# A change to a kernel

A Trainium2 kernel in Tile. Each change is traced through the code before it is run; then its result is given, and at the end why.

## The inputs

From the reference program:

~~~python
D_MODEL = 1024
BATCH = 1
SEQ = 256
DEPTH = 2
GRID_W = 64
CTX_LEN = 256
N_MIXERS = 4
Q_BLOCK = 128
ROPE_BASE = 10000.0
EPS = 1e-6
ADA_CHUNKS = 6
RET_HEADS = 4
RET_DK = D_MODEL // RET_HEADS
RET_DV = 2 * RET_DK
RET_CHUNK = 128
DIFF_HEADS = 8
DIFF_DH = D_MODEL // (2 * DIFF_HEADS)
DIFF_DV = 2 * DIFF_DH
NA_HEADS = 16
NA_DH = D_MODEL // NA_HEADS
NA_WIN_H = 8
NA_WIN_W = 16
MLA_HEADS = 16
MLA_Q_RANK = 256
MLA_KV_RANK = 128
MLA_NOPE = 64
MLA_ROPE = 32
MLA_V = 64
MLA_QK = MLA_NOPE + MLA_ROPE
FFN_HIDDEN = -(-8 * D_MODEL // (3 * 256)) * 256
HEAD_DIM = 64
ROT_DIM = HEAD_DIM // 4
ROPE_THETA = 500000.0
A_Q_HEADS = 8
A_KV_HEADS = 2
A_WINDOW = 128
B_GROUPS = ((128, 1), (512, 4), (2048, 16))
N_B_GROUPS = 3
B_HEADS_PER_GROUP = 4
D_FF = 4 * D_MODEL
PLE_DIM = 256
N_BRANCHES = 2
LN_EPS = 1e-5
DEEPNORM_ALPHA = (2 * DEPTH) ** 0.25
DEEPNORM_BETA = (8 * DEPTH) ** -0.25
A_Q_W = A_Q_HEADS * HEAD_DIM
A_KV_W = A_KV_HEADS * HEAD_DIM
B_W = B_HEADS * HEAD_DIM
def setup_inputs(seed=0):
    out = dict(first_inputs(seed))
    for name, value in second_inputs(seed + 1).items():
        if name != "x":
            out[name + "_2"] = value
    return out
def setup_inputs(seed=0):
    import zlib
    import numpy as np
    out = dict(_drawn_inputs(seed))
    spreads = {}
    factors = {'ret_norm_g': 8.0,
     'diff_q_norm_g': 8.0,
     'diff_k_norm_g': 8.0,
     'diff_lambda': 8.0,
     'diff_subln_g': 28.014,
     'b_gate_2': 8.0,
     'a_sink_2': 59.026,
     'w_branch_a_2': 3.319,
     'w_branch_b_2': 4.367,
     'b_ple_gate_2': 5.841}
    for name, (base, spread) in spreads.items():
        noise = np.random.default_rng([zlib.crc32(name.encode()), seed]).standard_normal(out[name].shape)
        drawn = base * np.exp(spread * noise) if base else spread * noise
        out[name] = __import__('jax').numpy.asarray(drawn.astype(out[name].dtype))
    for name, factor in factors.items():
        out[name] = (out[name] * factor).astype(out[name].dtype)
    return out
~~~

## The kernel

This version passes the check below. Parts that the changes do not touch are left out, as marked.

~~~python
import math
from contextlib import ExitStack
import concourse.bass as bass
import concourse.tile as tile
from concourse import bass_isa, mybir
from concourse._compat import with_exitstack
F32 = mybir.dt.float32
F32R = mybir.dt.float32r
BF16 = mybir.dt.bfloat16
AF = mybir.ActivationFunctionType
OP = mybir.AluOpType
AX = mybir.AxisListType
PSUM = bass.MemoryType.PSUM
D = 1024
RMS_EPS = 1e-6
LN_EPS = 1e-5
ALPHA = 4.0 ** 0.25
FFN = 2816
DFF = 4096
LAMBDA_INIT = 0.8 - 0.6 * math.exp(-0.3)
class Act:
    def __init__(self, hi, lo):
        self.hi, self.lo = hi, lo
@with_exitstack
def tile_blocks(ctx: ExitStack, tc: tile.TileContext, a, out, stop=None):
    nc = tc.nc
    pe, act, dve, pool = nc.tensor, nc.scalar, nc.vector, nc.gpsimd
    wp = ctx.enter_context(tc.tile_pool(name="weights", bufs=1))
    st = ctx.enter_context(tc.tile_pool(name="state", bufs=1))
    tp = ctx.enter_context(tc.tile_pool(name="temps", bufs=1))
    dr = ctx.enter_context(tc.tile_pool(name="dram", bufs=1, space=bass.MemoryType.DRAM))
    pp = ctx.enter_context(tc.tile_pool(name="psum", bufs=4, space=PSUM))
    SIZES = {"C0": 1024, "C1": 512, "P8": 2048, "P4": 1024, "D4": 1024, "G0": 1024, "G1": 1024}
# ... lines 34 to 37 left out
    def slot(tag, dt=F32R):
        return st.tile([128, SIZES[tag]], dt, tag=tag, name=tag)
    def t2(dt=F32):
        return tp.tile([128, 512], dt, tag="t2", name="t2", bufs=4)
    def tiny(n):
        if n > 8:
            return tp.tile([128, 16], F32, tag="tw", name="tw", bufs=2)[:, 0:n]
        return tp.tile([128, 8], F32, tag="ti", name="ti", bufs=20)[:, 0:n]
    def acc(rows=128, cols=512):
        return pp.tile([128, 512], F32, tag="acc", name="acc")[:rows, :cols]
    def sc(rows=128, cols=512):
        return pp.tile([128, 512], F32, tag="sc", name="sc", bufs=2)[:rows, :cols]
    def tr(cols=512):
        return pp.tile([128, 512], F32, tag="tr", name="tr", bufs=2)[:, :cols]
    def ta():
        return tp.tile([128, 512], F32, tag="ta", name="ta", bufs=4)
    def f(ap):
        return ap.bitcast(F32)
    def mm3(ps, lh, ll, rh, rl, start, stop):
        pe.matmul(ps, lh, rl, start=start, stop=False)
        pe.matmul(ps, lh, rh, start=False, stop=False)
        pe.matmul(ps, ll, rh, start=False, stop=stop)
    mhalf = st.tile([128, 8], F32, name="mhalf")
    pool.memset(mhalf, -0.5)
    act.activation(tiny(8), mhalf, AF.Tanh)
    cst = st.tile([128, 192], F32, name="cst")
    act.dma_start(cst, a["cst"])
    vec = st.tile([128, 224], F32, name="vec")
    nc.sync.dma_start(vec, a["vec"])
    row = st.tile([128, 280], F32, name="row")
    ident = cst[:, 0:128]
# ... lines 69 to 71 left out
    adab = vec[:, 16:112].rearrange("p (l c k) -> p l c k", l=2, c=6)
# ... lines 73 to 75 left out
    decay, qg, kg = row[:, 0:8], row[:, 8:72], row[:, 72:136]
    subg, sink = row[:, 136:264], row[:, 264:280]
# ... lines 78 to 85 left out
    def warm(n):
        z = slot("P4", F32)
        dve.memset(z[:, 0:512], 0.0)
        p = pp.tile([128, 512], F32, tag="acc", name="acc")
        for i in range(n):
            pe.matmul(p, z[:, 0:128], z[:, 0:512], start=True, stop=True)
    warm(5)
    def rsqrt(src, n, scale, eps):
        v = tiny(8)[:, :n]
        dve.tensor_scalar(v, src, scale, eps, op0=OP.mult, op1=OP.add)
        r = tiny(8)[:, :n]
        pool.tensor_tensor(r, v, mhalf[:, :n], op=OP.pow)
        return r
    def split(src, hi, lo):
        act.activation(hi, src, AF.Copy)
        dve.tensor_sub(lo, src, f(hi))
    def raw_units(src, kc, n):
        step = 1024 // n
        for k0 in range(0, kc, step):
            kk = min(step, kc - k0)
            r = wp.tile([128, 1024], F32, tag="raw", name="raw", bufs=3)[:, :kk * n]
            piece = src[:, k0:k0 + kk]
            if len(piece.shape) == 4:
                rv = r.rearrange("p (k s n) -> p k s n", k=kk, s=piece.shape[2])
                for i in range(piece.shape[2]):
                    nc.sync.dma_start(rv[:, :, i], piece[:, :, i])
            else:
                nc.sync.dma_start(r.rearrange("p (k n) -> p k n", n=n), piece)
            yield k0, kk, r
    bg, pace = [], [0.0, 120]
    def background(name, rate, jobs):
        bg.extend((name, rate, j) for j in jobs)
    def step():
        while bg:
            try:
                with tc.high_priority(offset=-pace[1]):
                    next(bg[0][2])
                return
            except StopIteration:
                bg.pop(0)
    def require(name):
        while any(b[0] == name for b in bg):
            step()
    def split_unit(r, n):
        h = wp.tile([128, 1024], F32R, tag="wh", name="wh", bufs=4)[:, :n]
        l = wp.tile([128, 1024], F32R, tag="wl", name="wl", bufs=4)[:, :n]
        split(r, h, l)
        return h, l
    def units(src, kc, n):
        for k0, kk, r in raw_units(src, kc, n):
            pace[0] = pace[0] + bg[0][1] if bg else 0.0
            while pace[0] >= 1:
                pace[0] -= 1
                step()
            h, l = split_unit(r, kk * n)
            hv, lv = h.rearrange("p (k n) -> p k n", n=n), l.rearrange("p (k n) -> p k n", n=n)
            yield k0, kk, hv, lv
    def rows_view(w):
        return w.rearrange("(k p) n -> p k n", p=128)
    def proj_tok(src, kc, tiles, n=512, t_outer=0):
        ps = [acc(cols=n) for _ in tiles]
        held = []
        for k0, kk, h, l in units(src, kc, n):
# ... lines 149 to 160 left out
    def run(g):
        r = None
        for r in g:
            pass
        return r
    def proj_feat(src, kc, n, x, t0, t1):
        ps = [acc(cols=t1 - t0) for _ in range(n // 128)]
        for k0, kk, h, l in units(src, kc, n):
            for i, p in enumerate(ps):
                for k in range(kk):
                    kg_ = k0 + k
                    w = slice(i * 128, (i + 1) * 128)
                    xh, xl = x.hi(kg_, t0, t1), x.lo(kg_, t0, t1)
                    mm3(p, h[:, k, w], l[:, k, w], xh, xl, kg_ == 0, kg_ == kc - 1)
        return ps
# ... lines 176 to 189 left out
    def ln_stats(xt):
        bs = tiny(12).rearrange("p (a b) -> p a b", a=2)
        for hf in range(2):
            dve.bn_stats(bs[:, hf], xt[:, hf * 512:(hf + 1) * 512])
        mv = tiny(2)
        dve.bn_aggr(mv, bs)
        return mv[:, 0:1], rsqrt(mv[:, 1:2], 1, 1.0, LN_EPS)
    def ln_rows(xt):
        mean, r = ln_stats(xt)
        nb = tiny(1)
        dve.scalar_tensor_tensor(nb, mean, -1.0, r, op0=OP.mult, op1=OP.mult)
        x0, x1 = xt[:, 0:512], xt[:, 512:1024]
        act.activation(x1, x1, AF.Identity, scale=r, bias=nb)
        dve.tensor_scalar(x0, x0, mean, r, op0=OP.subtract, op1=OP.mult)
        return [x0, x1]
    def turn(xn, c):
        ps = tr()
        for i in range(2):
            for t in range(2):
                o = ((c + i) % 4) * 128
                pe.transpose(ps[:, i * 256 + t * 128:i * 256 + t * 128 + 128], xn[t][(c + i) // 4][:, o:o + 128], ident)
        return ps.rearrange("p (c t) -> p c t", c=2)
    def affine(src, c, hi, lo, sc, sh):
        v = t2().rearrange("p (c t) -> p c t", c=2)
        act.activation(v[:, 0], src[:, 0], AF.Identity, scale=sc(c), bias=sh(c))
        dve.tensor_scalar(v[:, 1], src[:, 1], sc(c + 1), sh(c + 1), op0=OP.mult, op1=OP.add)
        split(v, hi, lo)
# ... lines 217 to 230 left out
    def proj_last(src, kc, tiles, epi, feat):
        ps = [[acc(), acc()] for _ in tiles] if len(tiles) == 2 else None
        assert ps or kc == 4
        def cols(k0, k1, n):
            return units(src[:, k0:k1, n * 512:(n + 1) * 512], k1 - k0, 512)
# ... lines 236 to 241 left out
        held = [list(cols(kc - 4, kc, n)) for n in range(2)]
        for t, (x, t0) in enumerate(tiles):
# ... lines 244 to 251 left out
            epi(t, p)
    def act256(hi, lo):
        hv, lv = hi.rearrange("p (c t) -> p c t", t=256), lo.rearrange("p (c t) -> p c t", t=256)
        x = Act(lambda k, a_, b_: hv[:, k, a_:b_], lambda k, a_, b_: lv[:, k, a_:b_])
        x.hv, x.lv = hv, lv
        x.quad = lambda k, col, hi: (hv if hi else lv)[:, k:k + 4, col:col + 128]
        return x
    def to_feat(s, hi, lo):
        pt = tr()
        for i in range(4):
            pe.transpose(pt[:, i * 128:(i + 1) * 128], s[:, i * 128:(i + 1) * 128], ident)
        split(pt.rearrange("p (c t) -> p c t", c=4), hi, lo)
    mods = [st.tile([128, 6, 8, 2], F32, name=f"mods{l}") for l in range(2)]
    tc_ = tiny(16)
    act.activation(tc_, cT, AF.Tanh, scale=0.5)
    sT = st.tile([128, 16], F32, name="sT")
    dve.scalar_tensor_tensor(sT, tc_, 1.0, cT, op0=OP.add, op1=OP.mult)
    dve.tensor_scalar(sT, sT, 0.5, None, op0=OP.mult)
    sTv = sT.rearrange("p (k s) -> p k s", s=2)
    sTh, sTl = [st.tile([128, 16], F32R, name=n_) for n_ in ("sTh", "sTl")]
    split(sT, sTh, sTl)
    sThv, sTlv = [t.rearrange("p (k s) -> p k s", s=2) for t in (sTh, sTl)]
    def ada_load(q):
        w = []
        for c in range(2):
            t = slot((("A2", "A3"), ("A4", "A5"), ("A6", "P8"), ("A2", "A3"))[q][c], F32).rearrange("p (k n) -> p k n", k=8)
            for k in (0, 4):
                nc.sync.dma_start(t[:, k:k + 4], rows_view(a["ada_w"][0])[:, k:k + 4, c * D + q * 256:c * D + q * 256 + 256])
            w.append(t)
        return w
    def ada_first(q, w):
        for c in range(2):
            ps = sc(rows=2, cols=256)
            for k0 in (0, 4):
                h, l = split_unit(w[c][:, k0:k0 + 4].rearrange("p k n -> p (k n)"), 1024)
                hv, lv = [t.rearrange("p (k n) -> p k n", n=256) for t in (h, l)]
                for k in range(4):
                    mm3(ps, sThv[:, k0 + k], sTlv[:, k0 + k], hv[:, k], lv[:, k], k0 + k == 0, k0 + k == 7)
            s = t2()[0:2, 0:256]
            act.activation(s, ps, AF.Copy)
            pt = tr(cols=4).rearrange("p (k s) -> p k s", s=2)
            for k in range(2):
                pe.transpose(pt[:, k], s[:, k * 128:(k + 1) * 128], ident[0:2, 0:2])
            dve.scalar_tensor_tensor(mods[0][:, c, q * 2:q * 2 + 2], pt, float(c),
                                     adab[:, 0, c, q * 2:q * 2 + 2].unsqueeze(2).to_broadcast([128, 2, 2]),
                                     op0=OP.add, op1=OP.add)
    def ada_cols(l, c, n, streams, gates=None, scratch=None):
        ac = [tp.tile([128, 256], F32, tag="ad", name="ad", bufs=2) for _ in streams]
        lo = c * D + n * 256
        if gates:
            for s in streams:
                nc.sync.dma_start(gates[s][:, n * 256:(n + 1) * 256], a["ada_b"][l, lo:lo + 256].partition_broadcast(128))
        for k0 in range(0, 8, 2):
            r = wp.tile([128, 512], F32, tag="rb", name="rb", bufs=2)
            rv = r.rearrange("p (k n) -> p k n", n=256)
            nc.sync.dma_start(rv, rows_view(a["ada_w"][l])[:, k0:k0 + 2, lo:lo + 256])
            for k in range(2):
                for s in streams:
                    w = sTv[:, k0 + k, s:s + 1]
                    if k0 + k == 0:
                        dve.tensor_scalar(ac[s], rv[:, k], w, None, op0=OP.mult)
                    else:
                        dve.scalar_tensor_tensor(ac[s], rv[:, k], w, ac[s], op0=OP.mult, op1=OP.add)
            yield
        for s in streams:
            rt = tp.tile([128, 256], F32, tag="ar", name="ar", bufs=1)
            pool.partition_all_reduce(rt, ac[s], 128, bass_isa.ReduceOp.add)
            if scratch is not None:
                nc.sync.dma_start(scratch[:, n * 256:(n + 1) * 256], rt[0:1])
                continue
            if gates:
                g = gates[s][:, n * 256:(n + 1) * 256]
                dve.tensor_add(g, g, rt)
                continue
            rv = rt.rearrange("p (k n) -> p k n", n=128)
            dve.tensor_tensor(rv, rv, ident.unsqueeze(1).to_broadcast([128, 2, 128]), op=OP.mult)
            m = tp.tile([128, 2], F32, tag="tb", name="tb", bufs=2)
            dve.tensor_reduce(m, rv, AX.X, OP.add)
            dve.scalar_tensor_tensor(mods[l][:, c, n * 2:n * 2 + 2, s], m, 1.0 if c in (1, 4) else 0.0,
                                     adab[:, l, c, n * 2:n * 2 + 2], op0=OP.add, op1=OP.add)
    def mod_fns(l, c, s):
        return (lambda k: mods[l][:, c + 1, k, s:s + 1]), (lambda k: mods[l][:, c, k, s:s + 1])
    def modulator(l, c, xs, acts):
        norm = {}
        def epi(t):
            norm[t] = rms_rows(xs[t])
        def feat(t):
            x, col, s = acts(t)
            feat_tile(norm[t], col, x, *mod_fns(l, c, s))
        return epi, feat
    def gated(xt, ps, gate, n):
        cs = slice(n * 512, (n + 1) * 512)
        t = t2()
        dve.tensor_tensor(t, ps, gate[:, cs], op=OP.mult)
        dve.tensor_add(xt[:, cs], xt[:, cs], t)
    ropeR_c = cb0[:, 0:512].rearrange("p (t d) -> p t d", t=2)
    ropeR_s = cb0[:, 512:1024].rearrange("p (t d) -> p t d", t=2)
    def act512(hh, hl):
        hv, lv = [[t.rearrange("p (c t) -> p c t", t=512) for t in ts] for ts in (hh, hl)]
        x = Act(lambda k, p, q: hv[k // 4][:, k % 4, p:q], lambda k, p, q: lv[k // 4][:, k % 4, p:q])
        x.pair = lambda k, col, hi: (hv if hi else lv)[k // 4][:, k % 4:k % 4 + 2, col:col + 256]
        x.quad = lambda k, col, hi: (hv if hi else lv)[k // 4][:, 0:4, col:col + 128]
        return x
# ... lines 355 to 384 left out
    log_gamma = st.tile([128, 8], F32, name="log_gamma")
    dve.tensor_scalar(log_gamma, decay, 0.0, None, op0=OP.min)
    dve.scalar_tensor_tensor(log_gamma, lg_p, -2.0, log_gamma, op0=OP.mult, op1=OP.add)
    ret_gh = st.tile([128, 16], F32, name="ret_gh")
    dve.tensor_scalar(ret_gh, ret_g, 0.5, None, op0=OP.mult)
    lg256, lg_neg = [st.tile([128, 8], F32, name=n_) for n_ in ("lg256", "lg_neg")]
    dve.tensor_scalar(lg256, log_gamma, 256.0, None, op0=OP.mult)
    dve.tensor_scalar(lg_neg, log_gamma, -1.0, None, op0=OP.mult)
    def mod_first(q):
        for s in range(2):
            sc, sh = mod_fns(0, 0, s)
            for k in (2 * q,):
                affine(xT[s][:, k:k + 2], k, h0.pair(k, s * 256, True), h0.pair(k, s * 256, False), sc, sh)
# ... lines 398 to 401 left out
    def ret_qk_src(h):
        return wqk[:, :, :, h * 256:(h + 1) * 256]
    def ret_decay(h):
        dt = slot("D4", F32).rearrange("p (j i) -> p j i", j=2)
        lf, lb = log_gamma[:, h:h + 1], log_gamma[:, 4 + h:5 + h]
        v2 = lambda t: t.rearrange("p (j i) -> p j i", j=2)
        u, v = t2(), t2()
        act.activation(u, cb1, AF.Exp, scale=lf, bias=lg256[:, h:h + 1])
        act.activation(v, cb1, AF.Exp, scale=lg_neg[:, 4 + h:5 + h], bias=lg256[:, 4 + h:5 + h])
        dve.tensor_tensor(dt[:, :, 0:256], v2(u), v2(v), op=OP.add)
        u, v = t2(), t2()
        dve.tensor_scalar(u, cb1, 0.0, lf, op0=OP.max, op1=OP.mult)
        dve.tensor_scalar(v, cb1, 0.0, lg_neg[:, 4 + h:5 + h], op0=OP.min, op1=OP.mult)
        dve.tensor_add(u, u, v)
        act.activation(dt[:, :, 256:512], v2(u), AF.Exp)
        for j in range(2):
            dg = dt[:, j, 256 + j * 128:384 + j * 128]
            dve.tensor_add(dg, dg, ident)
        return dt
# ... lines 421 to 439 left out
    def ret_in(h, g=None):
        qk, qkl = slot("A0"), slot("A1")
        qkv, qklv = [t.rearrange("p (c t) -> p c t", t=512) for t in (qk, qkl)]
        ret_qk(g or proj_tok(ret_qk_src(h), 8, tok4), qkv, qklv)
        vh, vl = [slot(t).rearrange("p (t d) -> p t d", t=4) for t in ("A2", "A3")]
        ps = run(proj_tok(wr[:, :, 2048 + h * 512:2560 + h * 512], 8, tok4))
        for t in range(4):
            split(ps[t], vh[:, t], vl[:, t])
        return qkv, qklv, vh, vl
# ... lines 449 to 463 left out
    def ret_gate(h):
        sg = slot("A6", F32).rearrange("p (c t) -> p c t", c=4)
        ps = proj_feat(wr[:, :, 4096 + h * 512:4608 + h * 512], 8, 512, h0, 0, 512)
        for c in range(4):
            th = t2()
            act.activation(th, ps[c], AF.Tanh, scale=0.5)
            dve.scalar_tensor_tensor(th, th, 1.0, ps[c], op0=OP.add, op1=OP.mult)
            act.activation(sg[:, c], th, AF.Copy, scale=ret_gh[:, h * 4 + c:h * 4 + c + 1])
        return sg
    def ret_av(loc, cro, vh, vl, sg, place):
# ... lines 474 to 505 left out
        return Act(lambda k, p, q: zv[:, k, p:q], lambda k, p, q: zlv[:, k, p:q])
    def ret_out(h, z, gates):
        xs = x_lat + x_ctx
        for n in range(2):
            src = wro[:, h * 4:h * 4 + 4, n * 512:(n + 1) * 512]
            ps = run(proj_tok(src, 4, [(z, t * 128) for t in range(4)]))
            for t in range(4):
                gated(xs[t], ps[t], gates[t // 2], n)
    first = proj_tok(ret_qk_src(0), 8, tok4)
    ada_first(0, w_first[0])
    for q in range(4):
# ... lines 517 to 520 left out
        mod_first(q)
        next(first)
        if q == 1:
            nc.sync.dma_start(cb1, a["ret_cst"][:, 0:512])
            nc.sync.dma_start(cb0, a["ret_cst"][:, 512:1536])
    gates = [slot("G0", F32), slot("G1", F32)]
    background("gate", 1, [ada_cols(0, 2, n, (0, 1), gates) for n in range(4)])
    background("ffn", 0.8, [ada_cols(0, c, n, (0, 1)) for c in (3, 4) for n in range(4)])
    pend = None
    for h in range(4):
        dt = ret_decay(h)
        qk, qkl, vh, vl = ret_in(h, first if h == 0 else None)
        loc, cro = ret_scores(qk, qkl, dt)
        if pend:
            require("gate")
        if pend and h < 3:
            ret_out(h - 1, pend, gates)
        sg = ret_gate(h)
        z = ret_av(loc, cro, vh, vl, sg, ("A0", "A1") if h == 3 else ("A4", "A5"))
        if h == 3:
            ret_out(2, pend, gates)
        pend = z
    require("ffn")
    x_all = x_lat + x_ctx
    h1 = act512([slot("H0"), slot("H1")], [slot("H2"), slot("H3")])
    epi, feat = modulator(0, 3, x_all, lambda t: (h1, t, t // 2))
    def gated_all(xs, gates, epi):
        def f_(t, ps):
            for n in range(2):
                gated(xs[t], ps[n], gates[t // 2], n)
            epi(t)
        return f_
    proj_last(wro[:, 12:16], 4, [(pend, t * 128) for t in range(4)], gated_all(x_all, gates, epi), feat)
    feat(3)
    def done(name, xs):
        if stop != name:
            return False
        for t, x in enumerate(xs):
            nc.sync.dma_start(out[t * 128:(t + 1) * 128], x)
        return True
    if done("ret", x_all):
        return
    def swiglu(l, x, ntok, cols, places, xs, gates, first_split, ends):
        w1, w2 = rows_view(a["ffn_w_in"][l]), rows_view(a["ffn_w_out"][l])
        per = 2048 // ntok
        nt = ntok // 128
        for part, (c0, c1) in enumerate(cols):
            hid = [None] * (c1 - c0)
            for c in range(c0, c1, 2):
                spans = [(0, ntok)]
                if first_split and c < 2 * first_split:
                    spans = [(0, ntok // 2), (ntok // 2, ntok)]
                if (c - c0) % per == 0:
                    th, tl = [slot(p).rearrange("p (c t) -> p c t", t=ntok) for p in places[(c - c0) // per]]
                held = [[(k0, kk, h, lo) for k0, kk, h, lo in units(w1[:, :, o + c * 128:o + c * 128 + 256], 8, 256)]
                        for o in (0, FFN)]
                for s in range(2):
                    i = (c - c0) % per + s
                    hid[c - c0 + s] = (th, tl, i)
                for p, q in spans:
                    ps = [[acc(cols=q - p) for _ in range(2)] for _ in range(2)]
                    for g in range(2):
                        for k0, kk, h, lo in held[g]:
                            for s in range(2):
                                w = slice(s * 128, s * 128 + 128)
                                for k in range(kk):
                                    mm3(ps[g][s], h[:, k, w], lo[:, k, w], x.hi(k0 + k, p, q), x.lo(k0 + k, p, q),
                                        k0 + k == 0, k0 + k == 7)
                    for s in range(2):
                        i = (c - c0) % per + s
                        u = t2()[:, 0:q - p]
                        act.activation(u, ps[0][s], AF.Tanh, scale=0.5)
                        dve.scalar_tensor_tensor(u, u, 1.0, ps[0][s], op0=OP.add, op1=OP.mult)
                        dve.scalar_tensor_tensor(u, u, 0.5, ps[1][s], op0=OP.mult, op1=OP.mult)
                        split(u, th[:, i, p:q], tl[:, i, p:q])
            require("gate")
            hx = Act(lambda k, p, q, hid=hid: hid[k][0][:, hid[k][2], p:q], lambda k, p, q, hid=hid: hid[k][1][:, hid[k][2], p:q])
            tiles = [(hx, t * 128) for t in range(nt)]
            last = part == len(cols) - 1
            if not last or nt > 2:
                c1_ = c1 - 4 if last else c1
                for n in range(2):
                    ps = run(proj_tok(w2[:, c0:c1_, n * 512:(n + 1) * 512], c1_ - c0, tiles))
                    for t in range(nt):
                        gated(xs[t], ps[t], gates[t // 2], n)
            if last:
                if nt > 2:
                    k_ = c1 - c0 - 4
                    hx = Act(lambda k, p, q, hx=hx: hx.hi(k + k_, p, q), lambda k, p, q, hx=hx: hx.lo(k + k_, p, q))
                    tiles, c0 = [(hx, t * 128) for t in range(nt)], c1 - 4
                epi, feat = ends()
                proj_last(w2[:, c0:c1], c1 - c0, tiles, gated_all(xs, gates, epi), feat)
                return feat
    gates = [slot("G0", F32), slot("G1", F32)]
    scratch = dr.tile([1, D], F32, name="gate_row")
    background("gate", 1, [ada_cols(0, 5, n, (0, 1), gates) for n in range(4)])
    background("mods", 1.3, [ada_cols(1, c, n, (0, 1)) for c in (0, 1) for n in range(4)])
    background("mods", 1.3, [ada_cols(1, 2, n, (0,), scratch=scratch) for n in range(4)])
    background("mods", 1.3, [ada_cols(1, c, n, (0,)) for c in (3, 4) for n in range(4)])
    hl1, hc1 = [None] * 2
    def l1_in():
        nonlocal hl1, hc1
        require("mods")
        hl1, hc1 = act256(slot("H0"), slot("H1")), act256(slot("H2"), slot("H3"))
        return modulator(1, 0, x_all, lambda t: ((hl1, hc1)[t // 2], t % 2, t // 2))
    feat = swiglu(0, h1, 512, [(0, 12), (12, 22)], [("A0", "A1"), ("A2", "A3"), ("A4", "A5")], x_all, gates, 1, l1_in)
    if done("L0", x_all):
        return
    lamv = tp.tile([128, 256], F32, tag="ad", name="ad", bufs=2)[:, 0:256]
    pool.dma_start(lamv, a["lam"].partition_broadcast(128))
    ropeD = tp.tile([128, 256], F32, tag="ar", name="ar", bufs=1)[:, 0:256]
    pool.dma_start(ropeD, a["diff_cst"])
    ropeD_c, ropeD_s = [ropeD[:, i * 128:(i + 1) * 128].rearrange("p (t d) -> p t d", t=2) for i in range(2)]
    prod = tp.tile([128, 256], F32, tag="ad", name="ad", bufs=2)[:, 0:128].rearrange("p (a d) -> p a d", a=2)
    lv = lamv.rearrange("p (a b d) -> p a b d", a=2, b=2)
    dve.tensor_tensor(prod, lv[:, :, 0], lv[:, :, 1], op=OP.mult)
    lsum = tiny(2)
    dve.tensor_reduce(lsum, prod, AX.X, OP.add)
    lexp = tiny(2)
    act.activation(lexp, lsum, AF.Exp)
    nlam = st.tile([128, 1], F32, name="nlam")
    dve.tensor_sub(nlam, lexp[:, 1:2], lexp[:, 0:1])
    dve.tensor_scalar(nlam, nlam, -LAMBDA_INIT, None, op0=OP.add)
    dve.tensor_scalar(subg, subg, 1.0 - LAMBDA_INIT, None, op0=OP.mult)
    def gain_tables(g, scale, tabs):
        gs = tp.tile([128, 256], F32, tag="ad", name="ad", bufs=2)[:, 0:64]
        dve.tensor_scalar(gs, g, scale, None, op0=OP.mult)
        dve.tensor_tensor(tabs[:, 0], ropeD_c, gs.unsqueeze(1).to_broadcast([128, 2, 64]), op=OP.mult)
        v = tabs[:, 1].rearrange("p t (r q d) -> p t r q d", r=2, q=2)
        c = ropeD_s.rearrange("p t (r q d) -> p t r q d", r=2, q=2)
        g4 = gs.rearrange("p (r q d) -> p r q d", r=2, q=2)
        for t in range(2):
            for q in range(2):
                dve.tensor_tensor(v[:, t, :, q], c[:, t, :, q], g4[:, :, 1 - q], op=OP.mult)
        return tabs
    tabs = slot("C1", F32).rearrange("p (i s t d) -> p i s t d", i=2, s=2, t=2)
    qtab = gain_tables(qg, 0.125, tabs[:, 0])
    ktab = gain_tables(kg, 1.0, tabs[:, 1])
    feat(3)
    wd = rows_view(a["diff_w_in"][0])
    tok2 = [(hl1, 0), (hl1, 128)]
    tokd = tok2 + [(hc1, 0), (hc1, 128)]
    def head_norm(ps, tab, t):
        u, v = t2(), t2()
        g3 = lambda x: x.rearrange("p (h d) -> p h d", h=8)
        act.activation(u, ps, AF.Square)
        ss = tiny(8)
        dve.tensor_reduce(ss, g3(u), AX.X, OP.add)
        r = rsqrt(ss, 8, 1.0 / 64, RMS_EPS)
        dve.tensor_tensor(g3(v), g3(ps), r.unsqueeze(2).to_broadcast([128, 8, 64]), op=OP.mult)
        if t is None:
            dve.tensor_tensor(g3(u), g3(v), kg.unsqueeze(1).to_broadcast([128, 8, 64]), op=OP.mult)
            return u
        w = t2()
        v5, w5 = [x.rearrange("p (h r q d) -> p h r q d", h=8, r=2, q=2) for x in (v, w)]
        s5 = tab[:, 1, t].rearrange("p (r q d) -> p r q d", r=2, q=2)
# ... lines 677 to 683 left out
    gates = [slot("G0", F32)]
# ... lines 685 to 691 left out
    def diff_q(n):
        for ps in proj_tok(wd[:, :, n * 512:(n + 1) * 512], 8, tok2):
            yield
        for t in range(2):
            tk = slice(t * 128, (t + 1) * 128)
            to_feat(head_norm(ps[t], qtab, t), qh[:, n * 4:n * 4 + 4, tk], ql[:, n * 4:n * 4 + 4, tk])
# ... lines 698 to 780 left out
    def weave(main, other, every=1):
        r, i = None, 0
        for r in main:
            i += 1
            if i % every == 0:
                next(other, None)
        return r
    run(diff_q(0))
# ... lines 789 to 792 left out
    kv1 = weave(diff_kv(1, ("A6", "P8"), ("A2", "A3")), att)
    run(att)
    o1 = [slot(t)[:, 0:1024].rearrange("p (h t) -> p h t", h=4) for t in ("H2", "H3")]
    att = diff_attend(1, kv1, *o1)
    od = Act(lambda k, p, q: (o0, o1)[k // 4][0][:, k % 4, p:q], lambda k, p, q: (o0, o1)[k // 4][1][:, k % 4, p:q])
    wdo = rows_view(a["diff_w_out"][0])
    epi, feat = modulator(1, 3, x_lat, lambda t: (h2, t, 0))
    epi = gated_all(x_lat, gates, epi)
    def diff_out():
        ps = [[acc() for _ in range(2)] for _ in range(2)]
        for half in range(2):
            held = []
            for n in range(2):
                for k0, kk, h, l in units(wdo[:, half * 4:half * 4 + 4, n * 512:(n + 1) * 512], 4, 512):
                    yield
                    held.append((n, half * 4 + k0, kk, h, l))
                    if not half:
                        for t in range(2):
                            out_mm(ps, t, held)
                        held = []
            if half:
                for t in range(2):
                    out_mm(ps, t, held)
                    if t:
                        feat(0)
                    epi(t, ps[t])
    def out_mm(ps, t, held):
        tk = (t * 128, t * 128 + 128)
        for n, k0, kk, h, l in held:
            for k in range(kk):
                mm3(ps[t][n], od.hi(k0 + k, *tk), od.lo(k0 + k, *tk), h[:, k], l[:, k], k0 + k == 0, k0 + k == 7)
    h2 = act256(slot("H0"), slot("H1"))
    g = diff_out()
    for i in range(9):
        next(att, None)
        if i % 2 == 0 and i < 8:
            next(g)
    run(att)
    run(g)
    feat(1)
    if done("diff", x_lat):
        return
    gates = [slot("G0", F32)]
    background("gate", 0.5, [ada_cols(1, 5, n, (0,), gates) for n in range(4)])
    hm = None
    def l2_in():
        nonlocal hm
        hm = act256(slot("H2"), slot("H3"))
        return (lambda t: None), (lambda t: feat_tile([x_lat[t][:, 0:512], x_lat[t][:, 512:1024]], t, hm))
    feat = swiglu(1, h2, 256, [(0, 22)], [("A0", "A3"), ("A1", "A4"), ("A2", "A5")], x_lat, gates, 0, l2_in)
    feat(1)
    if done("L1", x_lat):
        return
    m0, m1 = slot("C0", F32), slot("C1", F32)
    pool.dma_start(m0, a["masks"][:, 0:1024])
    pool.dma_start(m1, a["masks"][:, 1024:1536])
    mask_a = m0[:, 0:512].rearrange("p (t k) -> p t k", t=2)
    mask_b = [m0[:, 512:1024].rearrange("p (t k) -> p t k", t=2),
              m1[:, 0:256].unsqueeze(1).to_broadcast([128, 2, 256]),
              m1[:, 256:512].unsqueeze(1).to_broadcast([128, 2, 256])]
    gbh = st.tile([128, 2, 16], F32, name="gbh")
    dve.tensor_scalar(gbh, gate_b, 0.5, None, op0=OP.mult)
    xs = x_lat
    def gain(l, i):
        g, b = slot("X2", F32), slot("X3", F32)
        names = (("ln1_g_2", "ln1_b_2"), ("ln2_g_2", "ln2_b_2"))[i // 2]
        pool.dma_start(g, a[names[0]][l].partition_broadcast(128))
        pool.dma_start(b, a[names[1]][l].partition_broadcast(128))
        return g, b
    def post_norm(l, i, late=-150):
        g, b = gain(l, i)
        with tc.high_priority(offset=late):
            for t in range(2):
                dve.tensor_tensor(xs[t], xs[t], g, op=OP.mult)
                dve.tensor_add(xs[t], xs[t], b)
    for l in range(2):
# ... lines 869 to 875 left out
        for t in va_t + vb_t:
            pool.memset(f(t), 0.0)
        def va(kt, hl, kvh, odd):
            o = hl * 320 + kvh * 128 + (0 if odd else 64)
            return va_t[kt][:, o:o + 128]
        def vb_place(pair, arr):
            if pair < 4:
                return vb_t[pair // 2], arr * 384 + (pair % 2) * 192
            if pair == 4:
                return vb_t[2], arr * 192
            return vb_t[arr // 2], 1536 + (arr % 2) * 192
        def vb(kt, hl, head):
            t, o = vb_place(head // 2, kt * 2 + hl)
            o += (head % 2) * 64
            return t[:, o:o + 128]
        def rope(s, c0, nh, t):
            x = s[:, c0:c0 + nh * 64].rearrange("p (h d) -> p h d", d=64)
            uv = tp.tile([128, 256], F32, tag="ad", name="ad", bufs=2)
            u, v = [uv[:, i * 128:i * 128 + nh * 16].rearrange("p (h d) -> p h d", d=16) for i in range(2)]
            dve.tensor_tensor(u, x[:, :, 0:16], rope2_c[:, t].unsqueeze(1).to_broadcast([128, nh, 16]), op=OP.mult)
            for q in range(2):
                dve.tensor_tensor(v[:, :, q * 8:q * 8 + 8], x[:, :, 8 - q * 8:16 - q * 8],
                                   rope2_s[:, t, q * 8:q * 8 + 8].unsqueeze(1).to_broadcast([128, nh, 8]), op=OP.mult)
            dve.tensor_add(x[:, :, 0:16], u, v)
        def pairs_to_feat(srcs, npairs, dst, p0):
            for p in range(0, npairs, 2):
                m = min(2, npairs - p)
                ps = tr(cols=m * 256)
                for i in range(m):
                    for t in range(2):
                        pe.transpose(ps[:, i * 256 + t * 128:i * 256 + t * 128 + 128],
                                     srcs[t][:, (p + i) * 128:(p + i + 1) * 128], ident)
                split(ps.rearrange("p (c t) -> p c t", c=m), dst[0][:, p0 + p:p0 + p + m], dst[1][:, p0 + p:p0 + p + m])
        def v_split(ps, views):
            for src, hi, lo in views:
                split(src, hi, lo)
        def qkv(nb):
            for ps in proj_tok(wi[:, :, nb * 512:(nb + 1) * 512], 8, tokm):
# ... lines 914 to 965 left out
        def scores(q, k, base, qp, kp, mask, mx):
            s = ta().rearrange("p (t k) -> p t k", t=2)
            pr = slice(base, base + 64)
            for t in range(2):
                ps = sc(cols=256)
                tk = slice(t * 128, t * 128 + 128)
                mm3(ps, q[0][pr, qp, tk], q[1][pr, qp, tk], k[0][pr, kp], k[1][pr, kp], True, True)
                dve.tensor_tensor_reduce(out=s[:, t], in0=ps, in1=mask[:, t], scale=1.0, scalar=-3e38, op0=OP.add,
                                         op1=OP.max, accum_out=mx[:, t:t + 1])
            return s
        def probs_to_feat(s, hi, lo):
            ps = tr()
            for k in range(2):
                for t in range(2):
                    pe.transpose(ps[:, k * 256 + t * 128:k * 256 + t * 128 + 128], s[:, t, k * 128:k * 128 + 128], ident)
            split(ps, hi, lo)
# ... lines 982 to 985 left out
        def place():
            i = probs[0]
            probs[0] += 1
            if i % 2 == 0:
                probs[1] = slot(("H0", "H1")[(i // 2) % 2]).rearrange("p (u l n) -> p u l n", u=2, l=2)
            return probs[1][:, i % 2]
        def weigh(s, r, ps, v, first, last):
            dve.tensor_scalar(s[:, 0], s[:, 0], r[:, 0:1], None, op0=OP.mult)
            act.activation(s[:, 1], s[:, 1], AF.Copy, scale=r[:, 1:2])
            pt = place()
            probs_to_feat(s, pt[:, 0], pt[:, 1])
            for kt in range(2):
                ks = slice(kt * 256, kt * 256 + 256)
                mm3(ps, v(kt, 0), v(kt, 1), pt[:, 0, ks], pt[:, 1, ks], first and kt == 0, last and kt == 1)
        def attend_a():
            out = [None]
            def start(h):
                mx = tiny(2)
                return h, scores(qka, qka, (h % 2) * 64, h // 2, 4 + h // 4, mask_a, mx), mx
# ... lines 1005 to 1031 left out
            def start(n, g, mx):
                head = 4 * g + n
                return scores(qb, kb, (head % 2) * 64, head // 2, head // 2, mask_b[g], mx[:, g])
            def soft(ss, mx):
                nm = tiny(2)
                dve.tensor_reduce(nm, mx.rearrange("p g t -> p t g"), AX.X, OP.max, negate=True)
                sm = tiny(6).rearrange("p (g t) -> p g t", g=3)
                for g in range(3):
                    for t in range(2):
                        act.activation(ss[g][:, t], ss[g][:, t], AF.Exp, bias=nm[:, t:t + 1], accum_out=sm[:, g, t:t + 1])
                sd = tiny(2)
                dve.tensor_reduce(sd, sm.rearrange("p g t -> p t g"), AX.X, OP.add)
                r = tiny(2)
                dve.reciprocal(r, sd)
                return r
# ... lines 1047 to 1106 left out
        def epi(t, ps):
            for n in range(2):
                x = xs[t][:, n * 512:(n + 1) * 512]
                dve.scalar_tensor_tensor(x, x, ALPHA, ps[n], op0=OP.mult, op1=OP.add)
            rows[t] = ln_rows(xs[t])
        def feat(t):
            feat_tile(rows[t], t, hp, lambda c: lnv[:, l, 0, c:c + 1], lambda c: lnv[:, l, 1, c:c + 1])
# ... lines 1114 to 1176 left out
        def feat(t):
            if l == 0:
                feat_tile(rows[t], t, hm, lambda c: lnv[:, 0, 2, c:c + 1], lambda c: lnv[:, 0, 3, c:c + 1])
# ... lines 1180 to 1195 left out
    def feat(v):
        return v.reshape(-1, v.shape[-1] // 128, 128).transpose(2, 0, 1)
# ... lines 1198 to 1205 left out
    def rope2d(d):
        half, qt = d // 2, d // 4
        inv = np.power(f32(10000.0), -np.arange(qt, dtype=f32) / f32(qt)).astype(f32)
        cs, sn = [], []
        for p in (pos // 64, pos % 64):
            ang = (p.astype(f32)[:, None] * inv[None, :]).astype(f32).astype(np.float64)
            cs += [np.cos(ang), np.cos(ang)]
            sn += [-np.sin(ang), np.sin(ang)]
        return [tiles(np.concatenate(v, axis=1).astype(f32)) for v in (cs, sn)]
    def tiles(m):
        return m.reshape(2, 128, -1).transpose(1, 0, 2).reshape(128, -1)
# ... lines 1217 to 1230 left out
_OUTS = [((1, 256, 1024), 'float32')]
def kernel(**inputs):
# ... lines 1233 to 1239 left out
    for name, arr in _layouts(inputs).items():
        arrays[f"in_{name}_dram"] = arr
        aps[name] = nc.dram_tensor(f"in_{name}_dram", arr.shape, _mybir.dt.from_np(arr.dtype), kind="ExternalInput").ap()
    out = nc.dram_tensor("out_0_dram", (256, 1024), _mybir.dt.float32, kind="ExternalOutput").ap()
# ... lines 1244 to 1248 left out
~~~

## The check

Each version is built for the chip and then run in the instruction-level simulator with its race detector on. The run must end, and the outputs must be finite and agree with the reference within bounds. A version can fail by a data race, a semaphore race, a deadlock, NaN or inf, wrong values, a read of memory that it has not written, or a refusal by the build. The simulator fills memory that was never written with NaN and refuses most reads of bytes that still belong to an earlier tile. Tile gives a tile its slot at its first write; tiles of one tag take their slots in the order in which the code first writes them, while other ready work may be reordered; a deadlock over slots is found when the kernel is built. The race detector takes semaphore waits and drains, with what follows from them, as order. Queue order serves between TensorE's matmuls and transposes, except in the row-tile case below; on another engine it does not order a compute instruction's write after an earlier compute instruction's read, whatever the distance. It also counts as data races, when nothing orders them, two engines on one PSUM bank and 32-partition quadrant, reads included; two matmuls from different row tiles of one tiling mode into one bank and quadrant; and two Pool instructions in which different Q7 cores both read or both write the same 16 partitions, the cores being counted from each operand's start partition. A wait on an engine's compute instruction covers its earlier compute instructions. Most reads of SBUF or PSUM bytes last written under another tensor's name are refused, padding included.

## Change 1, to the kernel above

~~~diff
--- before.py
+++ after.py
@@ -112,14 +112,13 @@
             else:
                 nc.sync.dma_start(r.rearrange("p (k n) -> p k n", n=n), piece)
             yield k0, kk, r
-    bg, pace = [], [0.0, 120]
+    bg, pace = [], [0.0]
     def background(name, rate, jobs):
         bg.extend((name, rate, j) for j in jobs)
     def step():
         while bg:
             try:
-                with tc.high_priority(offset=-pace[1]):
-                    next(bg[0][2])
+                next(bg[0][2])
                 return
             except StopIteration:
                 bg.pop(0)
@@ -296,39 +295,38 @@
                                      adab[:, 0, c, q * 2:q * 2 + 2].unsqueeze(2).to_broadcast([128, 2, 2]),
                                      op0=OP.add, op1=OP.add)
     def ada_cols(l, c, n, streams, gates=None, scratch=None):
-        ac = [tp.tile([128, 256], F32, tag="ad", name="ad", bufs=2) for _ in streams]
-        lo = c * D + n * 256
+        ac = [tp.tile([128, 512], F32, tag="ad", name="ad", bufs=2) for _ in streams]
+        lo, cs = c * D + n * 512, slice(n * 512, (n + 1) * 512)
         if gates:
             for s in streams:
-                nc.sync.dma_start(gates[s][:, n * 256:(n + 1) * 256], a["ada_b"][l, lo:lo + 256].partition_broadcast(128))
-        for k0 in range(0, 8, 2):
+                nc.sync.dma_start(gates[s][:, cs], a["ada_b"][l, lo:lo + 512].partition_broadcast(128))
+        for k in range(8):
             r = wp.tile([128, 512], F32, tag="rb", name="rb", bufs=2)
-            rv = r.rearrange("p (k n) -> p k n", n=256)
-            nc.sync.dma_start(rv, rows_view(a["ada_w"][l])[:, k0:k0 + 2, lo:lo + 256])
-            for k in range(2):
-                for s in streams:
-                    w = sTv[:, k0 + k, s:s + 1]
-                    if k0 + k == 0:
-                        dve.tensor_scalar(ac[s], rv[:, k], w, None, op0=OP.mult)
-                    else:
-                        dve.scalar_tensor_tensor(ac[s], rv[:, k], w, ac[s], op0=OP.mult, op1=OP.add)
+            nc.sync.dma_start(r, a["ada_w"][l, k * 128:(k + 1) * 128, lo:lo + 512])
+            for s in streams:
+                w = sTv[:, k, s:s + 1]
+                if k == 0:
+                    dve.tensor_scalar(ac[s], r, w, None, op0=OP.mult)
+                else:
+                    dve.scalar_tensor_tensor(ac[s], r, w, ac[s], op0=OP.mult, op1=OP.add)
             yield
         for s in streams:
-            rt = tp.tile([128, 256], F32, tag="ar", name="ar", bufs=1)
-            pool.partition_all_reduce(rt, ac[s], 128, bass_isa.ReduceOp.add)
-            if scratch is not None:
-                nc.sync.dma_start(scratch[:, n * 256:(n + 1) * 256], rt[0:1])
-                continue
-            if gates:
-                g = gates[s][:, n * 256:(n + 1) * 256]
-                dve.tensor_add(g, g, rt)
-                continue
-            rv = rt.rearrange("p (k n) -> p k n", n=128)
-            dve.tensor_tensor(rv, rv, ident.unsqueeze(1).to_broadcast([128, 2, 128]), op=OP.mult)
-            m = tp.tile([128, 2], F32, tag="tb", name="tb", bufs=2)
-            dve.tensor_reduce(m, rv, AX.X, OP.add)
-            dve.scalar_tensor_tensor(mods[l][:, c, n * 2:n * 2 + 2, s], m, 1.0 if c in (1, 4) else 0.0,
-                                     adab[:, l, c, n * 2:n * 2 + 2], op0=OP.add, op1=OP.add)
+            for h in range(2):
+                cs = slice(n * 512 + h * 256, n * 512 + h * 256 + 256)
+                rt = tp.tile([128, 256], F32, tag="ar", name="ar", bufs=1)
+                pool.partition_all_reduce(rt, ac[s][:, h * 256:h * 256 + 256], 128, bass_isa.ReduceOp.add)
+                if scratch is not None:
+                    nc.sync.dma_start(scratch[:, cs], rt[0:1])
+                elif gates:
+                    dve.tensor_add(gates[s][:, cs], gates[s][:, cs], rt)
+                else:
+                    rv = rt.rearrange("p (k n) -> p k n", n=128)
+                    dve.tensor_tensor(rv, rv, ident.unsqueeze(1).to_broadcast([128, 2, 128]), op=OP.mult)
+                    m = tp.tile([128, 2], F32, tag="tb", name="tb", bufs=2)
+                    dve.tensor_reduce(m, rv, AX.X, OP.add)
+                    j = n * 4 + h * 2
+                    dve.scalar_tensor_tensor(mods[l][:, c, j:j + 2, s], m, 1.0 if c in (1, 4) else 0.0,
+                                             adab[:, l, c, j:j + 2], op0=OP.add, op1=OP.add)
     def mod_fns(l, c, s):
         return (lambda k: mods[l][:, c + 1, k, s:s + 1]), (lambda k: mods[l][:, c, k, s:s + 1])
     def modulator(l, c, xs, acts):
@@ -524,8 +522,9 @@
             nc.sync.dma_start(cb1, a["ret_cst"][:, 0:512])
             nc.sync.dma_start(cb0, a["ret_cst"][:, 512:1536])
     gates = [slot("G0", F32), slot("G1", F32)]
-    background("gate", 1, [ada_cols(0, 2, n, (0, 1), gates) for n in range(4)])
-    background("ffn", 0.8, [ada_cols(0, c, n, (0, 1)) for c in (3, 4) for n in range(4)])
+    background("gate", 1, [ada_cols(0, 2, n, (0, 1), gates) for n in range(2)])
+    background("ffn", 1, [ada_cols(0, c, n, (0, 1)) for c in (3, 4) for n in range(2)])
+    background("mods", 1, [ada_cols(1, 0, n, (0, 1)) for n in range(2)])
     pend = None
     for h in range(4):
         dt = ret_decay(h)
@@ -613,10 +612,10 @@
                 return feat
     gates = [slot("G0", F32), slot("G1", F32)]
     scratch = dr.tile([1, D], F32, name="gate_row")
-    background("gate", 1, [ada_cols(0, 5, n, (0, 1), gates) for n in range(4)])
-    background("mods", 1.3, [ada_cols(1, c, n, (0, 1)) for c in (0, 1) for n in range(4)])
-    background("mods", 1.3, [ada_cols(1, 2, n, (0,), scratch=scratch) for n in range(4)])
-    background("mods", 1.3, [ada_cols(1, c, n, (0,)) for c in (3, 4) for n in range(4)])
+    background("gate", 1, [ada_cols(0, 5, n, (0, 1), gates) for n in range(2)])
+    background("mods", 1, [ada_cols(1, 1, n, (0, 1)) for n in range(2)])
+    background("mods", 1, [ada_cols(1, 2, n, (0,), scratch=scratch) for n in range(2)])
+    background("mods2", 1, [ada_cols(1, c, n, (0,)) for c in (3, 4) for n in range(2)])
     hl1, hc1 = [None] * 2
     def l1_in():
         nonlocal hl1, hc1
@@ -626,12 +625,12 @@
     feat = swiglu(0, h1, 512, [(0, 12), (12, 22)], [("A0", "A1"), ("A2", "A3"), ("A4", "A5")], x_all, gates, 1, l1_in)
     if done("L0", x_all):
         return
-    lamv = tp.tile([128, 256], F32, tag="ad", name="ad", bufs=2)[:, 0:256]
+    lamv = tp.tile([128, 512], F32, tag="ad", name="ad", bufs=2)[:, 0:256]
     pool.dma_start(lamv, a["lam"].partition_broadcast(128))
     ropeD = tp.tile([128, 256], F32, tag="ar", name="ar", bufs=1)[:, 0:256]
     pool.dma_start(ropeD, a["diff_cst"])
     ropeD_c, ropeD_s = [ropeD[:, i * 128:(i + 1) * 128].rearrange("p (t d) -> p t d", t=2) for i in range(2)]
-    prod = tp.tile([128, 256], F32, tag="ad", name="ad", bufs=2)[:, 0:128].rearrange("p (a d) -> p a d", a=2)
+    prod = tp.tile([128, 512], F32, tag="ad", name="ad", bufs=2)[:, 0:128].rearrange("p (a d) -> p a d", a=2)
     lv = lamv.rearrange("p (a b d) -> p a b d", a=2, b=2)
     dve.tensor_tensor(prod, lv[:, :, 0], lv[:, :, 1], op=OP.mult)
     lsum = tiny(2)
@@ -643,7 +642,7 @@
     dve.tensor_scalar(nlam, nlam, -LAMBDA_INIT, None, op0=OP.add)
     dve.tensor_scalar(subg, subg, 1.0 - LAMBDA_INIT, None, op0=OP.mult)
     def gain_tables(g, scale, tabs):
-        gs = tp.tile([128, 256], F32, tag="ad", name="ad", bufs=2)[:, 0:64]
+        gs = tp.tile([128, 512], F32, tag="ad", name="ad", bufs=2)[:, 0:64]
         dve.tensor_scalar(gs, g, scale, None, op0=OP.mult)
         dve.tensor_tensor(tabs[:, 0], ropeD_c, gs.unsqueeze(1).to_broadcast([128, 2, 64]), op=OP.mult)
         v = tabs[:, 1].rearrange("p t (r q d) -> p t r q d", r=2, q=2)
@@ -796,6 +795,7 @@
     att = diff_attend(1, kv1, *o1)
     od = Act(lambda k, p, q: (o0, o1)[k // 4][0][:, k % 4, p:q], lambda k, p, q: (o0, o1)[k // 4][1][:, k % 4, p:q])
     wdo = rows_view(a["diff_w_out"][0])
+    require("mods2")
     epi, feat = modulator(1, 3, x_lat, lambda t: (h2, t, 0))
     epi = gated_all(x_lat, gates, epi)
     def diff_out():
@@ -833,7 +833,7 @@
     if done("diff", x_lat):
         return
     gates = [slot("G0", F32)]
-    background("gate", 0.5, [ada_cols(1, 5, n, (0,), gates) for n in range(4)])
+    background("gate", 0.5, [ada_cols(1, 5, n, (0,), gates) for n in range(2)])
     hm = None
     def l2_in():
         nonlocal hm
@@ -890,7 +890,7 @@
             return t[:, o:o + 128]
         def rope(s, c0, nh, t):
             x = s[:, c0:c0 + nh * 64].rearrange("p (h d) -> p h d", d=64)
-            uv = tp.tile([128, 256], F32, tag="ad", name="ad", bufs=2)
+            uv = tp.tile([128, 512], F32, tag="ad", name="ad", bufs=2)[:, 0:256]
             u, v = [uv[:, i * 128:i * 128 + nh * 16].rearrange("p (h d) -> p h d", d=16) for i in range(2)]
             dve.tensor_tensor(u, x[:, :, 0:16], rope2_c[:, t].unsqueeze(1).to_broadcast([128, nh, 16]), op=OP.mult)
             for q in range(2):
~~~

### Trace

1. The diff, hunk by hunk.
 - `pace` loses its 120 and `step()` loses `tc.high_priority(offset=-pace[1])`. This changes scheduling priority only.
 - `ada_cols` goes from 256 to 512 columns. `ac` in tag `ad` (bufs=2) doubles to 2 KiB. `rb` stays at 512 columns, one k per yield, 8 yields. `rt` in tag `ar` (bufs=1) stays at 256 and is written twice per stream.
 - Retention queue: gate 2 jobs, ffn 4 jobs, and new `mods` jobs `(1,0,n)`, 2 of them.
 - Layer-0 FFN queue: gate 2, `mods` (1,1) 2, `mods` (1,2) 2, and `mods2` for c=3,4, 4 jobs.
 - `lamv`, `prod`, `gs` and `uv` become 512-wide tiles of `ad`.
 - `require("mods2")` is added before `modulator(1, 3, ...)`. The last gate queue goes to 2 jobs.

2. Do the widened indices cover the data? n=0: lo = c*1024, h=0,1 give cs 0:256 and 256:512, j = 0, 2. n=1: lo = c*1024+512, cs 512:768 and 768:1024, j = 4, 6. So `mods[l][:, c, 0:8, s]` is fully written and the scratch row covers 0:1024. `a["ada_w"][l, k*128:(k+1)*128, lo:lo+512]` holds the same rows as `rows_view(...)[:, k]`, since "(k p) n -> p k n" puts row k*128+p at partition p. The last slice, c=5 n=1, ends at 6144, the six chunks' width. This closes on those index sums.

3. Are the operands legal? `partition_all_reduce(rt, ac[s][:, h*256:...])` has SBUF on both sides. The dve operands are SBUF with 128 partitions starting at 0, and `w` is a [128,1] scalar. `rt` after h=0 is released by its reader (`tensor_add`, dma or `tensor_reduce`), then written for h=1; no access of h=0 comes after h=1's write, so one slot is enough. Growth is 2 slots by 1 KiB, and the total cannot be formed from the printed lines.

4. Where do the job generators stand as the program is traced? `step()` calls `next(bg[0][2])`; on StopIteration it pops and continues the loop, so the step that finishes one job also starts the next up to its first yield. Each job therefore costs 8 steps, and its tail runs during the next job's first step. All rates here are 1, so each unit makes one step.
 - Retention, h=0: the `first` units are drawn before `background`, as the four `next(first)` precede it. Then v has 4 units and gate 4, giving 8.
 - h=1: qk 4 and v 4, giving 16. `require("gate")` finds gate job 1 at its last yield and makes step 17, which finishes it and starts ffn.
 - The rest of h=1 adds 8, h=2 16, h=3 16: step 57. The ffn jobs occupied 17 to 48 and ended in 49. `mods` (1,0) n=0 has 49 to 56, and n=1 starts at 57.
 - `proj_last` on `wro[:, 12:16]`: `held` draws two units for each n, 4 in all, giving step 61.
 (`proj_tok` and `proj_last` are partly left out; their printed loops draw from `units` as counted.)

5. The layer-0 FFN continues. The job in flight needs 62 to 64, and gate has 65 to 80. Part 0 has 6 pairs by 4 units, 24, giving step 85; gate ended in 81, so its `require` does nothing. `w2` with kc=12 has 12 units, giving 97. Part 1 has 5 pairs by 4, 20, giving 117. `mods` (1,1) held 81 to 96 and (1,2) held 97 to 112; step 113 began `mods2` job 0. `w2` with kc=6 has 6 units, giving 123. `l1_in` requires only "mods", already gone. `proj_last` has 4 units, giving 127. `mods2` job 0 took 113 to 120 and job 1 began in step 121. At 127, job 1 (c=3, n=1) stands at its seventh yield, k=6 done.

6. Does the exact count matter? `mods2` needs 33 steps to be finished. Between 1 and 32 steps in, some job has written `ac[0]` and not yet traced its all-reduce, even at its eighth yield. Only 15 were made, so a job is surely open when `lamv` is reached. In the version before, all such jobs were named "mods" and `require("mods")` emptied `bg`, so no `ad` tile was held open here. That is the guard the rename takes away.

7. What does the open job do to tag `ad`? Its order of first writes is: ..., `ac` of the open job, `lamv`, `prod`, `gs`, `gs`. With bufs=2 the open `ac` holds one slot and `lamv` takes the other. `prod` is first written by
 `dve.tensor_tensor(prod, lv[:, :, 0], lv[:, :, 1], op=OP.mult)`,
 which itself reads `lamv`, so `lamv` cannot be released before it. `prod` must get the slot of the open `ac`.

8. Can the open `ac` be released by pulling its later instructions forward? Its remaining accesses are traced after this block, at the next steps inside `diff_q`'s units. k=7 needs only an `rb` tile and can be moved ahead. The last reader is `pool.partition_all_reduce(rt, ac[s][:, ...])`, which writes `rt`, tag `ar`, bufs=1.
 The `ar` order in the code is: `rt` of job 0, `ropeD`, then `rt` of the open job. `ropeD` is written by `pool.dma_start(ropeD, a["diff_cst"])` before that `rt`, so it has the sole slot until its last reader.

9. When is `ropeD` released? Its readers are in `gain_tables`: `dve.tensor_tensor(tabs[:, 0], ropeD_c, gs...)` and the `v[:, t, :, q]` products from `ropeD_s` with `g4`, for `qtab` and `ktab`. They need `gs`, an `ad` tile whose first write follows that of `prod`. The ring is:
 `prod` waits for the open `ac`; `ac` for its all-reduce; that for `rt`; `rt` for `ropeD` to be released; `ropeD` for `gain_tables`; `gain_tables` for `gs`; `gs` comes after `prod`.
 No instruction of it can go first. Priority plays no part, because each edge is a slot or a data dependence.

10. Remaining places, briefly. `mods2` values are needed first by `modulator(1, 3, ...)`, whose lambdas run after `require("mods2")`; in value that is sound. `uv` in `rope` uses columns up to 256 of a 512-wide tile, each part written before it is read; the last gate queue is named "gate" and is empty by `require("gate")` in layer 1's `swiglu`, before `rope`. In retention the `mods` (1,0) jobs hold both `ad` slots, but no other `ad` user is printed there.

11. Weighing: the slot ring over `ad` and `ar` at the `lamv`/`ropeD` block holds on every schedule and is met when the kernel is built, before any value can be compared. Nothing else found competes with it. The forecast is a deadlock found by the build.

Verdict before the run: it deadlocks (chance of passing: 4 in 100).

### Result

The version deadlocked.

~~~text
DeadlockException: Deadlock detected!
Tile ad_7211 (needed by I-7212, InstTensorTensor from kernel.py::635) is waiting for a slot of tag 'ad' (without tag= or offset=, a tile's tag is its name) of pool 'temps' (bufs=2); all of that tag's slots are held by ad_6809, ad_7207.
Tile ar_7295 (needed by I-7296, InstPartitionAllReduce from kernel.py::317) is waiting for a slot of tag 'ar' (without tag= or offset=, a tile's tag is its name) of pool 'temps' (bufs=1); all of that tag's slots are held by ar_7209.
Tile rb_7350 (needed by I-7351, InstDMACopy from kernel.py::305) is waiting for a slot of tag 'rb' (without tag= or offset=, a tile's tag is its name) of pool 'weights' (bufs=2); all of that tag's slots are held by rb_7308, rb_7329.
Tile G0_9233 (needed by I-9245, InstDMACopy from kernel.py::302) is waiting for a slot of tag 'G0' (without tag= or offset=, a tile's tag is its name) of pool 'state' (bufs=1); all of that tag's slots are held by G0_7260.
Tile acc_7421 (needed by I-7444, InstMatmult from kernel.py::57) is waiting for a slot of tag 'acc' (without tag= or offset=, a tile's tag is its name) of pool 'psum' (bufs=4); all of that tag's slots are held by acc_7270, acc_7271, acc_7419, acc_7420.
Tile wh_7648 (needed by I-7650, InstActivation from kernel.py::100) is waiting for a slot of tag 'wh' (without tag= or offset=, a tile's tag is its name) of pool 'weights' (bufs=4); all of that tag's slots are held by wh_7428, wh_7461, wh_7494, wh_7527.
Tile raw_7755 (needed by I-7756, InstDMACopy from kernel.py::113) is waiting for a slot of tag 'raw' (without tag= or offset=, a tile's tag is its name) of pool 'weights' (bufs=3); all of that tag's slots are held by raw_7643, raw_7676, raw_7722.
If the tiles on a line above must be live at the same time, raise bufs= for their tag or give some of them another tag.
  line 1244, in kernel: with _tile.TileContext(nc, schedule_with_timeline_sim=True) as tc:
~~~

## Trying a fix

Step 9 found this ring: `ad_7211` is `prod`, `ad_6809` the open job's `ac`, `ad_7207` `lamv`, `ar_7295` its `rt`, `ar_7209` `ropeD`. Moving `lamv`, `prod` and both `gs` to `t2` cuts it, while `mods2` still runs on into the diff block.

~~~diff
--- before.py
+++ after.py
@@ -626,10 +626,10 @@
     if done("L0", x_all):
         return
-    lamv = tp.tile([128, 512], F32, tag="ad", name="ad", bufs=2)[:, 0:256]
+    lamv = t2()[:, 0:256]
     pool.dma_start(lamv, a["lam"].partition_broadcast(128))
     ropeD = tp.tile([128, 256], F32, tag="ar", name="ar", bufs=1)[:, 0:256]
     pool.dma_start(ropeD, a["diff_cst"])
     ropeD_c, ropeD_s = [ropeD[:, i * 128:(i + 1) * 128].rearrange("p (t d) -> p t d", t=2) for i in range(2)]
-    prod = tp.tile([128, 512], F32, tag="ad", name="ad", bufs=2)[:, 0:128].rearrange("p (a d) -> p a d", a=2)
+    prod = t2()[:, 0:128].rearrange("p (a d) -> p a d", a=2)
     lv = lamv.rearrange("p (a b d) -> p a b d", a=2, b=2)
     dve.tensor_tensor(prod, lv[:, :, 0], lv[:, :, 1], op=OP.mult)
@@ -643,5 +643,5 @@
     dve.tensor_scalar(subg, subg, 1.0 - LAMBDA_INIT, None, op0=OP.mult)
     def gain_tables(g, scale, tabs):
-        gs = tp.tile([128, 512], F32, tag="ad", name="ad", bufs=2)[:, 0:64]
+        gs = t2()[:, 0:64]
         dve.tensor_scalar(gs, g, scale, None, op0=OP.mult)
         dve.tensor_tensor(tabs[:, 0], ropeD_c, gs.unsqueeze(1).to_broadcast([128, 2, 64]), op=OP.mult)
~~~

`lamv`, `prod` and two `gs` fit the four `t2` slots, whose earlier tiles end in readers independent of `mods2`. `gain_tables` can then release `ropeD`, and the open job can write `rt`. No tile grows. `uv` comes after `bg` is emptied. The remaining risks are the SBUF total with the wider `ad`, which the printed lines do not settle, and left-out diff lines that now meet open jobs. A pass is likely. Chance of passing: 85 in 100.

The patched version passed the check.

The run confirms that the block and the open `mods2` job can be ordered once `lamv`, `prod` and `gs` leave `ad`, and that values and space hold; the patched version was not run on a chip. The patch cures the fault for the check, adds no wait on `bg`, and gives up no part of the change. `ropeD` still borrows the one `ar` slot, so `rt` of the open job waits for `gain_tables`. `uv` stays in `ad`, and no job is open there.

## Why change 1 failed

The rule that decides comes from the check's text: a tile waits for a slot of its tag, first writes keep code order, and a ring of slots that can never be released stops the build.

In the version before the change, `require("mods")` in `l1_in` ran every queued job to its end before this block, so no `ac` was open when the block borrowed `ad` and `ar`.

On a chip. The build stops while the instructions are being ordered, so no program exists and nothing reaches a chip.

On a chip. The build stops while the instructions are being ordered, so no program exists and nothing reaches a chip.

The trace in hindsight. The forecast was right, and steps 7 to 9 decided it. The count recomputes: 57 after retention, 61 after `proj_last`, then 85, 97, 117, 123 and 127 in layer 0, so 15 of the 33 `mods2` steps are made. Steps 4 and 5 rest partly on the left-out bodies of `proj_tok` and `proj_last`, as the trace says, and step 8 on `diff_q` being the next to draw units. The failing run bears out that a job was open at `lamv`. The patched version leaves `ropeD` in `ar` and passes, so retagging the `ad` tiles of the block was enough.

To carry over. When background generators borrow a pool tag, and a job is renamed so that a `require` no longer drains it, check at each other user of that tag whether a half-run job still holds a slot, and whether what that job still has to run needs a slot or a value that the waiting code must give up first.
